# A change to a kernel

A Trainium2 kernel in Tile. Each change is traced through the code before it is run; then its result is given, and at the end why.

## The inputs

From the reference program:

~~~python
D_MODEL = 1024
BATCH = 1
SEQ = 512
DEPTH = 2
GROUP_WIDTH = D_MODEL // 4
MIX_WIDTH = 4 * GROUP_WIDTH
FOX_HEADS = 4
FOX_HEAD_DIM = GROUP_WIDTH // FOX_HEADS
Q_BLOCK = 128
GLA_HEADS = 4
GLA_DV = GROUP_WIDTH // GLA_HEADS
GLA_DK = GLA_DV // 2
GLA_GATE_RANK = 16
GLA_GATE_TAU = 16.0
GLA_CHUNK = 64
MLA_HEADS = 4
MLA_NOPE_DIM = 64
MLA_ROPE_DIM = 32
MLA_V_DIM = GROUP_WIDTH // MLA_HEADS
MLA_Q_LORA = 256
MLA_KV_LORA = 128
ROPE_THETA = 10000.0
SSM_D_INNER = GROUP_WIDTH
SSM_HEAD_DIM = 64
SSM_HEADS = SSM_D_INNER // SSM_HEAD_DIM
SSM_GROUPS = 2
SSM_STATE = 128
SSM_CONV = 4
SSM_CHUNK = 128
SSM_CONV_DIM = SSM_D_INNER + 2 * SSM_GROUPS * SSM_STATE
FFN_HIDDEN = -(-8 * D_MODEL // (3 * 256)) * 256
EPS = 1e-6
IN_COLS = sum(IN_SPLITS)
kernel_name = "hybrid_fox_gla_mla_ssd_block"
~~~

The reference program's inputs, by name, type and shape:

~~~text
x: float32 [1, 512, 1024]
positions: int32 [1, 512]
norm1: float32 [2, 1024]
w_in: float32 [2, 1024, 3000]
fox_f_bias: float32 [2, 4]
gla_gate_w2: float32 [2, 16, 128]
gla_gate_b: float32 [2, 128]
gla_out_norm: float32 [2, 64]
mla_q_norm: float32 [2, 256]
mla_w_uq: float32 [2, 256, 384]
mla_kv_norm: float32 [2, 128]
mla_w_ukv: float32 [2, 128, 512]
ssm_conv_w: float32 [2, 4, 768]
ssm_conv_b: float32 [2, 768]
ssm_dt_bias: float32 [2, 4]
ssm_A_log: float32 [2, 4]
ssm_D: float32 [2, 4]
ssm_norm: float32 [2, 256]
w_out: float32 [2, 1024, 1024]
norm2: float32 [2, 1024]
w_gate: float32 [2, 1024, 2816]
w_up: float32 [2, 1024, 2816]
w_down: float32 [2, 2816, 1024]
final_norm: float32 [1024]
~~~

## The kernel

This version passes the check below. Parts that the changes do not touch are left out, as marked.

~~~python
import numpy as np
import concourse.bass as bass
import concourse.tile as tile
from concourse import mybir
AF = mybir.ActivationFunctionType
ALU = mybir.AluOpType
F32 = mybir.dt.float32
F32R = mybir.dt.float32r
I32 = mybir.dt.int32
PSUM = bass.MemoryType.PSUM
P = 128
T = 512
NB = T // P
D = 1024
KC = D // P
HID = 2816
HC = HID // P
EPS = 1e-6
FQ, FK, FV, FF = 0, 256, 512, 768
GQ, GK, GV, GR, GG = 772, 900, 1028, 1284, 1540
MCQ, MCKV, MKR = 1556, 1812, 1940
SZ, SXBC, SDT = 1972, 2228, 2996
NEG = -1.0e30
TAU = 16.0
AHEAD = 2
LOOKAHEAD = 2
RATE_F, RATE_M = 2, 2
FRONT_COLS = (GR, GR + 128, SZ, SZ + 128) + tuple(SXBC + 128 * j for j in range(6))
RINGS = dict(a=8, b=8, l=8, m=4, gv=2, fv=2, gg=1, gq=1, as_=3, at=2, g=5, f=6)
ACT_SET = "natural_log_exp_and_others"
HID_PARTS = ((0, 8), (8, 15), (15, 22))
def on_pool(i):
    return False
def _rope_inv():
    return np.float32(10000.0) ** (-(np.arange(16, dtype=np.float32) / np.float32(16.0)))
def _consts():
    c = np.zeros((P, 2), np.float32)
    d = np.arange(P) % 32
    c[:, 0] = _rope_inv()[d % 16]
    c[:, 1] = np.where(d < 16, -1.0, 1.0)
    return c
def _pieces():
    full = 6.283185307179586476925286766559
    rest, out = full, []
    for bits in (8, 8, 8, 24):
        m, e = np.frexp(rest)
        q = np.floor(m * 2.0 ** bits) / 2.0 ** bits * 2.0 ** e
        out.append(float(np.float32(q)))
        rest = rest - out[-1]
    return out
def trunk(tc, I, out, depth=2, dbg=None):
    nc = tc.nc
    PE, V, S, G = nc.tensor, nc.vector, nc.scalar, nc.gpsimd
    def blk(i, n=P):
        return slice(i * n, (i + 1) * n)
    from contextlib import ExitStack
    with ExitStack() as es:
        pool = lambda name, bufs=1, **k: es.enter_context(tc.tile_pool(name=name, bufs=bufs, **k))
        cp = pool("const")
        xp = pool("resid")
        ap = pool("act", bufs=8)
        wp = pool("weights", bufs=3)
        sp = pool("small", bufs=1)
        mp = pool("mix", bufs=1)
        pj = pool("psum_proj", bufs=2, space=PSUM)
        pm = pool("psum_mix", bufs=4, space=PSUM)
        pa = pool("psum_acc", bufs=2, space=PSUM)
        def ps_proj(name):
            return pj.tile([P, T], F32, tag="pj", name=name)
        def ps_mix(name):
            return pm.tile([P, T], F32, tag="pm", name=name)
        def ps_acc(name):
            return pa.tile([P, T], F32, tag="pa", name=name)
        def tmp(tag, name, cols=T, dt=F32, parts=P):
            return mp.tile([parts, cols], dt, tag=tag, bufs=RINGS[tag], name=name)
        ones = cp.tile([P, P], F32, name="ones")
        V.memset(ones, 1.0)
        onec = ones[:, 0:1]
        ident = cp.tile([P, P], F32, name="ident")
        G.affine_select(ident, ones, pattern=[[-1, P]], compare_op=ALU.is_equal, fill=0.0, base=0,
                        channel_multiplier=1)
        tri = cp.tile([P, P], F32, name="tri")
        G.affine_select(tri, ones, pattern=[[1, P]], compare_op=ALU.is_ge, fill=0.0, base=0,
                        channel_multiplier=-1)
        zeros = tmp("f", "zeros", P)
        V.memset(zeros, 0.0)
        maskT = cp.tile([P, P], F32, name="maskT")
        G.affine_select(maskT, zeros, pattern=[[1, P]], compare_op=ALU.is_ge, fill=NEG, base=0,
                        channel_multiplier=-1)
        maskA = cp.tile([P, T], F32, name="maskA")
# ... lines 91 to 93 left out
        ones_h = cp.tile([P, P], F32, name="ones_h")
# ... lines 95 to 97 left out
        gmask = cp.tile([P, 64], I32, name="gmask")
        for half in range(2):
            V.tensor_copy(gmask[blk(half, 64)], tri[blk(half, 64), blk(half, 64)])
        restart = cp.tile([P, 8, 64], F32, name="restart")
        V.memset(restart, 1.0)
        V.memset(restart[:, :, 0:1], 0.0)
        sel = cp.tile([40, 4, P], F32R, name="sel")
        for h in range(4):
            V.tensor_tensor(sel[:, h, :], ident[0:40, 4 + h:5 + h].broadcast_to((40, P)),
                            ident[0:40, 36 + h:37 + h].broadcast_to((40, P)), op=ALU.add)
        S.preload_act_table_set(ACT_SET)
        xb = []
        for b in range(NB):
            xb.append([])
            for half in range(2):
                t = tmp("a", f"x_{b}_{half}")
                nc.sync.dma_start(t, I["x"][0, blk(b), blk(half, T)])
                xb[b].append(t)
        prow = tmp("f", "prow", P)
        V.memset(prow, 0.0)
        for src, r0, n in (("norm1", 0, 16), ("norm2", 16, 16)):
            nc.scalar.dma_start(prow[r0:r0 + n, :], I[src].rearrange("l (k p) -> (l k) p", p=P))
        nc.scalar.dma_start(prow[32:80, :], I["ssm_conv_w"].rearrange("l t (k p) -> (l t k) p", p=P))
        nc.scalar.dma_start(prow[80:92, :], I["ssm_conv_b"].rearrange("l (k p) -> (l k) p", p=P))
# ... lines 122 to 125 left out
        nc.scalar.dma_start(prow[104:112, :], I["final_norm"].rearrange("(k p) -> k p", p=P))
        for half in range(2):
            nc.scalar.dma_start(prow[112:114, blk(half, 64)], I["gla_out_norm"])
        bc = cp.tile([P, 2, 16], F32, name="bc")
        for i, nm in enumerate(("fox_f_bias", "ssm_dt_bias", "ssm_A_log", "ssm_D")):
            nc.gpsimd.dma_start(bc[:, :, 4 * i:4 * i + 4], I[nm].unsqueeze(0).broadcast_to((P, 2, 4)))
        posi = tmp("g", "posi", T, I32)
        nc.gpsimd.dma_start(posi, I["positions"].broadcast_to((P, T)))
        rc = cp.tile([P, 2], F32, name="rc")
        nc.gpsimd.dma_start(rc, I["rope_const"])
        pps = ps_mix("pps")
        PE.transpose(pps[:, 0:P], prow, ident)
        pc = cp.tile([P, P], F32, name="pc")
        V.tensor_copy(pc, pps[:, 0:P])
        col = lambda i: pc[:, i:i + 1]
        dcol = cp.tile([P, 2, 2], F32, name="dcol")
        for c in range(2):
# ... lines 143 to 145 left out
        gsgn = cp.tile([P, 8], F32, name="gsgn")
        V.memset(gsgn[:, 0:4], -1.0)
        V.memset(gsgn[:, 4:8], 1.0)
        gbias = cp.tile([P, 2, 8], F32, name="gbias")
        gfac = cp.tile([P, 2, 8], F32, name="gfac")
        V.tensor_tensor(gbias, bc[:, :, 0:8], gsgn.unsqueeze(1).broadcast_to((P, 2, 8)), op=ALU.mult)
        V.memset(gfac, -1.0)
        S.activation(gfac[:, :, 4:8], bc[:, :, 8:12], AF.Exp)
        V.tensor_scalar(gfac[:, :, 4:8], gfac[:, :, 4:8], -1.0, None, op0=ALU.mult)
        cs = cp.tile([P, T], F32, name="cs")
        def rope_tables():
            ang, kk, ab = tmp("g", "ang"), tmp("g", "kk"), tmp("g", "ab")
            V.tensor_copy(ang, posi)
            V.tensor_scalar(ang, ang, rc[:, 0:1], None, op0=ALU.mult)
            V.tensor_scalar(kk, ang, float(1.0 / (2.0 * np.pi)), 12582912.0, op0=ALU.mult, op1=ALU.add)
            V.tensor_scalar(kk, kk, -12582912.0, None, op0=ALU.add)
            for c in _pieces():
                V.scalar_tensor_tensor(ang, kk, -c, ang, op0=ALU.mult, op1=ALU.add)
            pi = float(np.nextafter(np.float32(np.pi), np.float32(0)))
            V.tensor_scalar(ang, ang, pi, -pi, op0=ALU.min, op1=ALU.max)
            V.scalar_tensor_tensor(ab, ang, -1.0, ang, op0=ALU.mult, op1=ALU.max)
            V.tensor_scalar(ab, ab, -1.0, float(np.pi / 2), op0=ALU.mult, op1=ALU.add)
            S.activation(cs[64:96], ab[64:96], AF.Sin)
            S.activation(cs[96:128], ang[96:128], AF.Sin)
            V.tensor_scalar(cs[96:128], cs[96:128], rc[96:128, 1:2], None, op0=ALU.mult)
            V.memset(cs[0:64], 1.0)
        class Weights:
            def __init__(self):
                self.queue, self.ready, self.n = [], [], 0
            def add(self, load, nk, ncol, pack=None):
                self.queue.append((load, nk, ncol, pack))
            def fetch(self):
                load, nk, ncol, pack = self.queue.pop(0)
                i, n = self.n, nk * ncol
                self.n += 1
                raw = wp.tile([P, 1024], F32, tag="wr", name=f"wr{i}")
                load(raw[:, :n].rearrange("p (k c) -> p k c", k=nk), raw)
                h = wp.tile([P, 1024], F32R, tag="wh", name=f"wh{i}")
                lo = wp.tile([P, 1024], F32R, tag="wl", name=f"wl{i}")
                if pack is None:
                    S.copy(h[:, :n], raw[:, :n])
                    E = G if on_pool(i) else V
                    E.tensor_tensor(lo[:, :n], raw[:, :n], h.bitcast(F32)[:, :n], op=ALU.subtract)
                else:
                    for dst, src in pack:
                        S.copy(dst(h), src(raw))
                        V.tensor_tensor(dst(lo), src(raw), dst(h.bitcast(F32)), op=ALU.subtract)
                    nk, ncol = pack_shape[nk, ncol]
                    n = nk * ncol
                self.ready.append(tuple(t[:, :n].rearrange("p (k c) -> p k c", k=nk) for t in (h, lo)))
            def get(self):
                while self.queue and len(self.ready) < AHEAD + 1:
                    self.fetch()
                return self.ready.pop(0)
        W = Weights()
        pack_shape = {(2, 384): (2, 512), (1, 512): (1, 512)}
        def add_block(*srcs):
            nk = sum(s.shape[0] for s in srcs) // P
            def load(v, raw):
                k = 0
                for s in srcs:
                    n = s.shape[0] // P
                    nc.sync.dma_start(v[:, k:k + n, :], s.rearrange("(k p) c -> p k c", p=P))
                    k += n
            W.add(load, nk, srcs[0].shape[1])
        def add_small(l):
            def load(v, raw):
                G.memset(raw, 0.0)
                w = I["w_in"][l].rearrange("(k p) c -> p k c", p=P)
                for dst, src, n in ((0, FF, 4), (4, SDT, 4), (32, GG, 16), (64, MKR, 32), (96, MKR + 16, 16),
                                    (112, MKR, 16)):
                    nc.sync.dma_start(v[:, :, dst:dst + n], w[:, :, src:src + n])
            W.add(load, KC, P)
        def add_mla(l):
            v8 = lambda t, n: t[:, :8 * n].rearrange("p (k c) -> p k c", k=8)
            cut = lambda a, n, w: (lambda t: v8(t, w)[:, :, a:a + n])
            W.add(lambda v, raw: nc.sync.dma_start(v, I["mla_w_uq"][l].rearrange("(k p) c -> p k c", p=P)), 2, 384,
                  [(cut(d0, n, 128), cut(s0, n, 96)) for d0, s0, n in ((0, 0, 96), (96, 80, 16), (112, 64, 16))])
            dst = lambda i: (lambda t: t[:, blk(i, 256)].rearrange("p (h c) -> p h c", h=4))
            src = lambda i: (lambda t: t[:, :512].rearrange("p (h c) -> p h c", h=4)[:, :, blk(i, 64)])
            W.add(lambda v, raw: nc.sync.dma_start(raw[:, :512], I["mla_w_ukv"][l]), 1, 512,
                  [(dst(i), src(i)) for i in range(2)])
        def layer_weights(l):
            win, wout = I["w_in"][l], I["w_out"][l]
            cols = lambda c0: add_block(win[:, c0:c0 + P])
            add_small(l)
            for c0 in FRONT_COLS + (GQ, GK):
                cols(c0)
            tok = lambda c0: (add_block(win[0:512, c0:c0 + 256]), add_block(win[512:1024, c0:c0 + 256]))
            tok(GV)
            for c0 in (MCKV, MCQ, MCQ + P, FK, FQ):
                cols(c0)
            tok(FV)
            cols(FK + P)
            cols(FQ + P)
            add_mla(l)
            for i in range(4):
                add_block(wout[768:1024, blk(i, 256)], wout[256:512, blk(i, 256)])
            for r0 in (0, 512):
                for i in range(2):
                    add_block(wout[r0:r0 + 256, blk(i, 512)])
            for j0, j1 in HID_PARTS:
                for j in range(j0, j1):
                    add_block(I["w_gate"][l][:, blk(j)])
                    add_block(I["w_up"][l][:, blk(j)])
                for m in range(KC):
                    add_block(I["w_down"][l, j0 * P:j1 * P, blk(m)])
        for l in range(depth):
            layer_weights(l)
        def prod(ps, w, act, c0=0):
            wh, wl = w
            n = len(act)
            for k, (ah, al) in enumerate(act):
                PE.matmul(ps, lhsT=wh[:, k, c0:c0 + P], rhs=ah, start=k == 0, stop=False)
                PE.matmul(ps, lhsT=wl[:, k, c0:c0 + P], rhs=ah, start=False, stop=False)
                PE.matmul(ps, lhsT=wh[:, k, c0:c0 + P], rhs=al, start=False, stop=k == n - 1)
        def prod_tok(ps, parts, b):
            n = len(parts)
            for k, ((ah, al), wh, wl) in enumerate(parts):
                PE.matmul(ps, lhsT=ah[:, blk(b)], rhs=wh, start=k == 0, stop=False)
                PE.matmul(ps, lhsT=ah[:, blk(b)], rhs=wl, start=False, stop=False)
                PE.matmul(ps, lhsT=al[:, blk(b)], rhs=wh, start=False, stop=k == n - 1)
        def rsqrt(ps, n, tag, name, r=None):
            v, t = tmp(tag, f"{name}v"), tmp(tag, f"{name}t")
            r = tmp(tag, f"{name}r") if r is None else r
            V.tensor_scalar(v, ps, 1.0 / n, EPS, op0=ALU.mult, op1=ALU.add)
            S.activation(t, v, AF.Ln)
            S.activation(r, t, AF.Exp, scale=-0.5)
            S.activation(t, r, AF.Square)
            V.scalar_tensor_tensor(v, t, -0.5, v, op0=ALU.mult, op1=ALU.mult)
            V.scalar_tensor_tensor(r, v, 1.5, r, op0=ALU.add, op1=ALU.mult)
            return r
        class Norm:
            def __init__(self, g0, name, final=False):
                self.g0, self.name, self.final, self.act = g0, name, final, []
            def chunk(self, k):
                name, g = self.name, col(self.g0 + k)
                ah = ap.tile([P, T], F32 if self.final else F32R, tag="ah", name=f"{name}h{k}")
                S.activation(ah, xT[k], AF.Copy, scale=g)
                if not self.final:
                    al = ap.tile([P, T], F32R, tag="al", name=f"{name}l{k}")
                    V.scalar_tensor_tensor(al, xT[k], g, ah.bitcast(F32), op0=ALU.mult, op1=ALU.subtract)
                    ah = (ah, al)
                self.act.append(ah)
                if k == 0:
                    self.acc = sp.tile([P, T], F32, tag="nacc", name=f"{name}acc")
                    S.activation(self.acc, xT[k], AF.Square)
                else:
                    sq = tmp("f", f"{name}q{k}")
                    S.activation(sq, xT[k], AF.Square)
                    G.tensor_tensor(self.acc, self.acc, sq, op=ALU.add)
            def finish(self):
                ps = ps_mix(f"{self.name}ms")
                PE.matmul(ps, lhsT=ones, rhs=self.acc, start=True, stop=True)
                r = sp.tile([P, T], F32, tag="rn", name=f"{self.name}r")
                return self.act, rsqrt(ps, D, "f", self.name, r)
        def token_column(r, name):
            pr = ps_mix(f"{name}p")
            for b in range(NB):
                PE.matmul(pr[:, b:b + 1], lhsT=r[0:1, blk(b)], rhs=onec[0:1], start=True, stop=True)
            c = sp.tile([P, 4], F32, tag="rcol", name=name)
            V.tensor_copy(c, pr[:, 0:4])
            return c
        def mix_tile(name):
            return tmp("m", f"{name}mix")
        def mix_operand(src, name):
            h = ap.tile([P, T], F32R, tag="ah", name=f"{name}mh")
            lo = ap.tile([P, T], F32R, tag="al", name=f"{name}ml")
            S.copy(h, src)
            V.tensor_tensor(lo, src, h.bitcast(F32), op=ALU.subtract)
            return h, lo
        def joint_gates(l, sm, res):
            ps = ps_mix(f"jg{l}")
            for b in range(NB):
                PE.transpose(ps[:, 8 * b:8 * b + 8], sm[0:8, blk(b)], ident[0:8, 0:8])
            j = lambda nm: sp.tile([P, 4, 8], F32, tag=f"j{nm}", name=f"j{nm}{l}")
            f2 = lambda t: t.rearrange("p b c -> p (b c)")
            bcast = lambda t: t.unsqueeze(1).broadcast_to((P, 4, 8))
            y, e, s, s2, p, spl, a, csum, tot = (j(n) for n in ("y", "e", "s", "q", "p", "sp", "a", "cs", "tot"))
            V.tensor_tensor(y, ps[:, 0:32].rearrange("p (b c) -> p b c", b=4), bcast(gsgn), op=ALU.mult)
            V.tensor_tensor(y, y, bcast(gbias[:, l, :]), op=ALU.add)
            V.scalar_tensor_tensor(e, y, -1.0, y, op0=ALU.mult, op1=ALU.max)
            S.activation(e, e, AF.Exp, scale=-1.0)
            V.tensor_scalar(s, e, 2.0, None, op0=ALU.add)
            V.reciprocal(s, s)
            V.tensor_tensor(s, e, s, op=ALU.mult)
            V.tensor_tensor(s2, s, s, op=ALU.mult)
            V.tensor_scalar(p, s2, 2.0 / 17, None, op0=ALU.mult)
            for k in range(7, 0, -1):
                V.scalar_tensor_tensor(p, p, 2.0 / (2 * k + 1), s2, op0=ALU.add, op1=ALU.mult)
            V.scalar_tensor_tensor(p, p, 2.0, s, op0=ALU.add, op1=ALU.mult)
            V.scalar_tensor_tensor(spl, y, 0.0, p, op0=ALU.max, op1=ALU.add)
            V.tensor_tensor(a, spl, bcast(gfac[:, l, :]), op=ALU.mult)
            yield
            pc_ = ps_mix(f"jc{l}")
            PE.matmul(pc_[:, 0:32], lhsT=tri, rhs=f2(a), start=True, stop=True)
            PE.matmul(pc_[:, 32:64], lhsT=ones, rhs=f2(a), start=True, stop=True)
            V.tensor_copy(f2(csum), pc_[:, 0:32])
            V.tensor_copy(f2(tot), pc_[:, 32:64])
            pre = sp.tile([P, 3, 4], F32, tag="jpre", name=f"jpre{l}")
            V.tensor_copy(pre[:, 0, :], tot[:, 0, 0:4])
            for b in (1, 2):
                V.tensor_tensor(pre[:, b, :], pre[:, b - 1, :], tot[:, b, 0:4], op=ALU.add)
            V.tensor_tensor(csum[:, 1:4, 0:4], csum[:, 1:4, 0:4], pre, op=ALU.add)
            yield
            pr = ps_mix(f"jr{l}")
            for b in range(NB):
                PE.transpose(pr[0:8, blk(b)], csum[:, b, :], ident)
            rows = sm[0:8]
            S.copy(rows, pr[0:8, :])
            rr = sp.tile([40, T], F32R, tag="jrr", name=f"jrr{l}")
            V.memset(rr.bitcast(F32), 0.0)
            V.tensor_copy(rr[0:8], rows)
            V.tensor_tensor(rr[32:40], rows, rr.bitcast(F32)[0:8], op=ALU.subtract)
            ncs = sp.tile([P, 4, 4], F32, tag="jn", name=f"jn{l}")
            V.tensor_scalar(ncs, csum[:, :, 4:8], -1.0, None, op0=ALU.mult)
            dec = sp.tile([P, 4, 4], F32, tag="jd", name=f"jd{l}")
            V.tensor_tensor(dec, ncs, tot[:, :, 4:8], op=ALU.add)
            res.update(rows=rows, rr=rr, spl=spl, ncs=ncs, dec=dec, tot=tot)
        def ssm(l, fr, g_, res):
# ... lines 366 to 369 left out
            etot = sp.tile([P, 4, 4], F32, tag="jet", name=f"jet{l}")
# ... lines 371 to 443 left out
        def gla_gate(l, sm, res):
            w2 = sp.tile([48, P], F32, tag="w2", name=f"w2{l}")
            nc.gpsimd.dma_start(w2[32:48], I["gla_gate_w2"][l])
            pg = ps_mix(f"gg{l}")
            PE.matmul(pg, lhsT=w2[32:48], rhs=sm[32:48, :], start=True, stop=True)
            b2 = col(92 + l)
            mn, e = tmp("g", f"gmn{l}"), tmp("g", f"ge{l}")
            V.tensor_scalar(mn, pg, b2, 0.0, op0=ALU.add, op1=ALU.min)
            S.activation(e, pg, AF.Abs, bias=b2)
            S.activation(e, e, AF.Exp, scale=-1.0)
            S.activation(e, e, AF.Ln, bias=onec)
            G.tensor_tensor(mn, mn, e, op=ALU.subtract)
            yield
            Gc = tmp("gg", f"gG{l}")
            V.tensor_tensor_scan(Gc, restart.rearrange("p c t -> p (c t)"), mn, 0.0, op0=ALU.mult, op1=ALU.add)
            res.append(Gc)
        def gla(l, q, k, v, rg, Gc, res):
# ... lines 461 to 469 left out
            eg = sp.tile([P, 8], F32, tag="geg", name=f"geg{l}")
# ... lines 471 to 487 left out
            def roles(h):
                qs, ks = (tmp("b", f"{nm}{l}_{h}", parts=96) for nm in ("gqs", "gks"))
                a = 32 * h
                first = lambda t, a: c8(t[a:a + 32])[:, :, 0:32]
                second = lambda t, a: c8(t[a:a + 32])[:, :, 32:64]
                for t, src, ed, half in ((qs, q, eqd, second), (ks, k, ekd, first)):
                    G.memset(t, 0.0)
                    V.tensor_tensor(half(t, 0), half(src, a), half(e32, a), op=ALU.mult)
                    V.tensor_tensor(first(t, 32), first(src, a), first(ed, a), op=ALU.mult)
                    V.tensor_tensor(second(t, 64), second(src, a), second(ed, a), op=ALU.mult)
                return qs, ks
            st = [None]
            for c in range(7):
# ... lines 501 to 505 left out
                s = mp.tile([P, 64], F32, tag=f"gst{c}", name=f"gst{l}_{c}")
# ... lines 507 to 548 left out
        def attention(l, nm, kd, qh, kh, v, res):
            def front(h, qb):
                n, u = (qb + 1) * P, f"{nm}{l}_{h}_{qb}"
                ps = ps_mix(f"s{u}")
                PE.matmul(ps[:, :n], lhsT=qh[h][:kd, blk(qb)], rhs=kh[h][:kd, :n], start=True, stop=True)
                s = tmp("as_", f"as{u}")
                mx = sp.tile([P, 2], F32, tag="amx", bufs=8, name=f"mx{u}")
                V.tensor_tensor_reduce(s[:, :n], ps[:, :n], maskA[:, T - n:], 1.0, 3.0e38, ALU.add, ALU.min,
                                       accum_out=mx[:, 0:1])
                S.activation(s[:, :n], s[:, :n], AF.Exp, scale=-1.0, bias=mx[:, 0:1], accum_out=mx[:, 1:2])
                V.reciprocal(mx[:, 1:2], mx[:, 1:2])
                V.tensor_scalar(s[:, :n], s[:, :n], mx[:, 1:2], None, op0=ALU.mult)
                return s
            def back(h, qb, s, o):
                n, u = (qb + 1) * P, f"{nm}{l}_{h}_{qb}"
                pt = ps_mix(f"pt{u}")
                for kb in range(qb + 1):
                    PE.transpose(pt[:, blk(kb)], s[:, blk(kb)], ident)
                t = tmp("at", f"at{u}")
                S.copy(t[:, :n], pt[:, :n])
                for kb in range(qb + 1):
                    PE.matmul(o[blk(h % 2, 64), blk(qb)], lhsT=v[kb // 2][:, blk(4 * (kb % 2) + h, 64)],
                              rhs=t[:, blk(kb)], start=False, stop=kb == qb, skip_group_check=True)
            blocks = [(h, qb) for h in range(4) for qb in range(NB)]
            o, held = None, []
            for i in range(len(blocks) + LOOKAHEAD):
                if i < len(blocks):
                    held.append(front(*blocks[i]))
                if i >= LOOKAHEAD:
                    h, qb = blocks[i - LOOKAHEAD]
                    if (h % 2, qb) == (0, 0):
                        o = ps_acc(f"{nm}o{l}_{h // 2}")
                        V.memset(o, 0.0)
                    back(h, qb, held.pop(0), o)
                    if (h % 2, qb) == (1, NB - 1):
                        res.append(mix_operand(o, f"{nm}{l}_{h // 2}"))
                yield
        def latents(l, cq, ckv, res):
            for nm, chunks, g0 in (("k", [ckv], 98 + l), ("q", cq, 94 + 2 * l)):
# ... lines 588 to 592 left out
                if len(sqs) == 2:
                    G.tensor_tensor(sqs[0], sqs[0], sqs[1], op=ALU.add)
                ps = ps_mix(f"mn{nm}{l}")
                PE.matmul(ps, lhsT=ones, rhs=sqs[0], start=True, stop=True)
                rn = rsqrt(ps, P * len(chunks), "f", f"mr{nm}{l}")
                parts = []
                for i, c in enumerate(chunks):
                    V.scalar_tensor_tensor(c, c, col(g0 + i), rn, op0=ALU.mult, op1=ALU.mult)
                    h = tmp("l", f"m{nm}h{l}_{i}", dt=F32R)
                    lo = tmp("l", f"m{nm}l{l}_{i}", dt=F32R)
                    S.copy(h, c)
                    V.tensor_tensor(lo, c, h.bitcast(F32), op=ALU.subtract)
                    parts.append((h, lo))
                res[nm] = parts
                yield
        class Runner:
            def __init__(self):
                self.act = []
            def start(self, gen, rate=1):
                self.act.append((gen, rate))
            def step(self):
                for item in list(self.act):
                    for _ in range(item[1]):
                        if next(item[0], self) is self:
                            self.act.remove(item)
                            break
            def drain(self, *gens):
                while any(g in [a[0] for a in self.act] for g in gens):
                    self.step()
        R = Runner()
        xT = [xp.tile([P, T], F32, name=f"xT{k}") for k in range(KC)]
        norm = Norm(0, "n1_0")
        for k in range(KC):
            ps = ps_proj(f"xt_{k}")
            for b in range(NB):
                PE.transpose(ps[:, blk(b)], xb[b][k // 4][:, blk(k % 4)], ident)
            if k % 2:
                S.copy(xT[k], ps)
            else:
                V.tensor_copy(xT[k], ps)
            norm.chunk(k)
        for l in range(depth):
            act, r = norm.finish()
            ps = ps_proj(f"sm{l}")
            prod(ps, W.get(), act)
            sm = sp.tile([P, T], F32, tag="sm", name=f"sm{l}")
            V.tensor_tensor(sm, ps, r, op=ALU.mult)
            gates = {}
            R.start(joint_gates(l, sm, gates))
            R.step()
            rcol = token_column(r, f"rcol{l}")
            rg, fr = [], []
            for j in range(10):
                ps = ps_proj(f"ft{l}_{j}")
                prod(ps, W.get(), act)
                a = tmp("f", f"fa{l}_{j}")
                if j < 4:
                    V.tensor_tensor(a, ps, r, op=ALU.mult)
                else:
                    c = tmp("f", f"cv{l}_{j}")
                    V.tensor_tensor(c, ps, r, op=ALU.mult)
                    wc = lambda t: col(32 + l * 24 + t * 6 + j - 4)
                    S.activation(a, c, AF.Identity, scale=wc(3), bias=col(80 + l * 6 + j - 4))
                    for n in (1, 2, 3):
                        V.scalar_tensor_tensor(a[:, n:], c[:, :T - n], wc(3 - n), a[:, n:], op0=ALU.mult, op1=ALU.add)
                o = tmp("b" if j < 2 else "a", f"fo{l}_{j}")
                silu = S.activation(o, a, AF.Silu)
                (rg if j < 2 else fr).append(o)
                if l == 0 and j == 1:
                    rope_tables()
                R.step()
            with tc.issue_after(silu.ins):
                S.preload_act_table_set(ACT_SET)
            mix_a = {"s": [], "g": []}
            Gl = []
            R.start(gla_gate(l, sm, Gl))
            R.start(ssm(l, fr, gates, mix_a["s"]), 2)
            R.step()
            def plain(tag, name, scale=1.0):
                ps = ps_proj(f"{name}{l}")
                prod(ps, W.get(), act)
                t = tmp(tag, f"{name}t{l}")
                V.scalar_tensor_tensor(t, ps, scale, r, op0=ALU.mult, op1=ALU.mult)
                R.step()
                return t
            def tokens(tag):
                v = [tmp(tag, f"{tag}{l}_{i}") for i in range(2)]
                ws = [W.get(), W.get()]
                parts = [(act[k], ws[k // 4][0][:, k % 4, :], ws[k // 4][1][:, k % 4, :]) for k in range(KC)]
                for b in range(NB):
                    ps = ps_proj(f"{tag}p{l}_{b}")[:, 0:256]
                    prod_tok(ps, parts, b)
                    S.activation(v[b // 2][:, blk(b % 2, 256)], ps, AF.Copy, scale=rcol[:, b:b + 1])
                    if b % 2:
                        R.step()
                return v
            gq = plain("b", "gq", 32.0 ** -0.5)
            gk = plain("b", "gk")
            gv = tokens("gv")
            R.start(gla(l, gq, gk, gv, rg, Gl[0], mix_a["g"]), 2)
            ckv = plain("f", "mckv")
            cq = [plain("f", f"mcq{c}") for c in range(2)]
# ... lines 695 to 719 left out
            for hd in range(4):
# ... lines 721 to 723 left out
                V.scalar_tensor_tensor(t, ps, -(96.0 ** -0.5), cs, op0=ALU.mult, op1=ALU.mult)
                mqh.append(t)
                if hd % 2:
                    R.step()
            wk = W.get()
            mkh = [tmp("b", f"mkh{l}_{hd}") for hd in range(4)]
            for c in range(2):
                ps = ps_proj(f"uk{l}_{c}")
                prod(ps, wk, lat["k"], c0=c * P)
                S.copy(mkh[2 * c][0:64], ps[0:64])
                last = V.tensor_copy(mkh[2 * c + 1][0:64], ps[64:128])
            R.step()
            x, x2 = tmp("f", f"mrx{l}"), tmp("f", f"mrx2{l}")
            V.tensor_tensor(x[64:128], sm[64:128], cs[64:128], op=ALU.mult)
            S.copy(x2[64:96], x[96:128])
            with tc.issue_after(last.ins):
                V.tensor_tensor(mkh[0][64:96], x[64:96], x2[64:96], op=ALU.add)
            V.tensor_copy(mkh[0][96:128], mkh[0][64:96])
            for hd in range(1, 4):
                V.tensor_copy(mkh[hd][64:128], mkh[0][64:128])
            mv = [tmp("l", f"mv{l}_{i}") for i in range(2)]
            for b in range(NB):
                ps = ps_proj(f"uv{l}_{b}")[:, 0:256]
                prod_tok(ps, [(lat["k"][0], wk[0][:, 0, 256:512], wk[1][:, 0, 256:512])], b)
                S.copy(mv[b // 2][:, blk(b % 2, 256)], ps)
            R.step()
            g_m = attention(l, "m", P, mqh, mkh, mv, mix_m)
            R.start(g_m, RATE_M)
            norm = Norm(16 + l * 8, f"n2_{l}")
            ops = [mix_operand(t, f"mo{l}_{i}") for i, t in enumerate(mix_a["s"] + mix_a["g"])]
            for i in range(4):
                w = W.get()
                for c in range(2):
                    m = 2 * i + c
                    ps = ps_proj(f"oa{l}_{m}")
                    prod(ps, w, ops, c0=c * P)
                    V.tensor_tensor(xT[m], xT[m], ps, op=ALU.add)
                    R.step()
            for nm, ops in (("f", mix_f), ("m", mix_m)):
                if nm == "m":
                    R.drain(g_m)
                for i in range(2):
                    w = W.get()
                    for c in range(4):
                        m = 4 * i + c
                        ps = ps_proj(f"o{nm}{l}_{m}")
                        prod(ps, w, ops, c0=c * P)
                        V.tensor_tensor(xT[m], xT[m], ps, op=ALU.add)
                        R.step()
                        if nm == "m":
                            norm.chunk(m)
            act, r = norm.finish()
            last_layer = l == depth - 1
            norm = Norm(104, "nf", final=True) if last_layer else Norm((l + 1) * 8, f"n1_{l + 1}")
            for j0, j1 in HID_PARTS:
                us = []
                for j in range(j0, j1):
                    pg = ps_proj(f"g{l}_{j}")
                    prod(pg, W.get(), act)
                    t, s = tmp("f", f"ft{l}_{j}"), tmp("f", f"fs{l}_{j}")
                    V.tensor_tensor(t, pg, r, op=ALU.mult)
                    silu = S.activation(s, t, AF.Silu)
                    G.tensor_tensor(s, s, r, op=ALU.mult)
                    pu = ps_proj(f"u{l}_{j}")
                    prod(pu, W.get(), act)
                    V.tensor_tensor(t, pu, s, op=ALU.mult)
                    uh = tmp("a", f"uh{l}_{j}", dt=F32R)
                    ul = tmp("b", f"ul{l}_{j}", dt=F32R)
                    S.copy(uh, t)
                    V.tensor_tensor(ul, t, uh.bitcast(F32), op=ALU.subtract)
                    us.append((uh, ul))
                if j1 == HC:
                    with tc.issue_after(silu.ins):
                        S.preload_act_table_set(ACT_SET)
                for m in range(KC):
                    ps = ps_proj(f"d{l}_{j0}_{m}")
                    prod(ps, W.get(), us)
                    V.tensor_tensor(xT[m], xT[m], ps, op=ALU.add)
                    if j1 == HC:
                        norm.chunk(m)
        xg, r = norm.finish()
        rcol = token_column(r, "frcol")
        for b in range(NB):
            for half in range(2):
                ps = ps_proj(f"fo{b}_{half}")
                for k in range(4):
                    PE.transpose(ps[:, blk(k)], xg[4 * half + k][:, blk(b)], ident)
                o = tmp("g", f"foo{b}_{half}")
                if half:
                    V.tensor_scalar(o, ps, rcol[:, b:b + 1], None, op0=ALU.mult)
                else:
                    S.activation(o, ps, AF.Copy, scale=rcol[:, b:b + 1])
                nc.sync.dma_start(out[0, blk(b), half * 512:half * 512 + 512], o)
_INS = ["x", "positions", "norm1", "w_in", "fox_f_bias", "gla_gate_w2", "gla_gate_b", "gla_out_norm",
        "mla_q_norm", "mla_w_uq", "mla_kv_norm", "mla_w_ukv", "ssm_conv_w", "ssm_conv_b", "ssm_dt_bias",
        "ssm_A_log", "ssm_D", "ssm_norm", "w_out", "norm2", "w_gate", "w_up", "w_down", "final_norm"]
def kernel(**inputs):
    import concourse.bacc as bacc
    from concourse.bass_utils import run_bass_kernel_spmd
    nc = bacc.Bacc("TRN2", target_bir_lowering=False, num_devices=1)
    arrays = {f"in_{n}_dram": np.ascontiguousarray(inputs[n]) for n in _INS}
    arrays["in_rope_const_dram"] = _consts()
    I = {}
    for n in _INS + ["rope_const"]:
        a = arrays[f"in_{n}_dram"]
        I[n] = nc.dram_tensor(f"in_{n}_dram", a.shape, mybir.dt.from_np(a.dtype), kind="ExternalInput").ap()
    out = nc.dram_tensor("out_0_dram", (1, T, D), F32, kind="ExternalOutput").ap()
    with tile.TileContext(nc) as tc:
        trunk(tc, I, out)
    r = run_bass_kernel_spmd(nc, [arrays], core_ids=[0])
    return r.results[0]["out_0_dram"]
~~~

## The check

Each version is built for the chip and then run in the instruction-level simulator with its race detector on. The run must end, and the outputs must be finite and agree with the reference within bounds. A version can fail by a data race, a semaphore race, a deadlock, NaN or inf, wrong values, a read of memory that it has not written, or a refusal by the build. The simulator fills memory that was never written with NaN and refuses most reads of bytes that still belong to an earlier tile. Tile gives a tile its slot at its first write; tiles of one tag take their slots in the order in which the code first writes them, while other ready work may be reordered; a deadlock over slots is found when the kernel is built.

## Change 1, to the kernel above

~~~diff
--- before.py
+++ after.py
@@ -62,6 +62,7 @@
         wp = pool("weights", bufs=3)
         sp = pool("small", bufs=1)
         mp = pool("mix", bufs=1)
+        dp = pool("dram", space=bass.MemoryType.DRAM)
         pj = pool("psum_proj", bufs=2, space=PSUM)
         pm = pool("psum_mix", bufs=4, space=PSUM)
         pa = pool("psum_acc", bufs=2, space=PSUM)
@@ -106,13 +107,12 @@
             V.tensor_tensor(sel[:, h, :], ident[0:40, 4 + h:5 + h].broadcast_to((40, P)),
                             ident[0:40, 36 + h:37 + h].broadcast_to((40, P)), op=ALU.add)
         S.preload_act_table_set(ACT_SET)
-        xb = []
-        for b in range(NB):
-            xb.append([])
-            for half in range(2):
+        xb = [[], []]
+        for half in range(2):
+            for b in range(NB):
                 t = tmp("a", f"x_{b}_{half}")
                 nc.sync.dma_start(t, I["x"][0, blk(b), blk(half, T)])
-                xb[b].append(t)
+                xb[half].append(t)
         prow = tmp("f", "prow", P)
         V.memset(prow, 0.0)
         for src, r0, n in (("norm1", 0, 16), ("norm2", 16, 16)):
@@ -129,10 +129,7 @@
         bc = cp.tile([P, 2, 16], F32, name="bc")
         for i, nm in enumerate(("fox_f_bias", "ssm_dt_bias", "ssm_A_log", "ssm_D")):
             nc.gpsimd.dma_start(bc[:, :, 4 * i:4 * i + 4], I[nm].unsqueeze(0).broadcast_to((P, 2, 4)))
-        posi = tmp("g", "posi", T, I32)
-        nc.gpsimd.dma_start(posi, I["positions"].broadcast_to((P, T)))
         rc = cp.tile([P, 2], F32, name="rc")
-        nc.gpsimd.dma_start(rc, I["rope_const"])
         pps = ps_mix("pps")
         PE.transpose(pps[:, 0:P], prow, ident)
         pc = cp.tile([P, P], F32, name="pc")
@@ -155,6 +152,9 @@
         cs = cp.tile([P, T], F32, name="cs")
         def rope_tables():
             ang, kk, ab = tmp("g", "ang"), tmp("g", "kk"), tmp("g", "ab")
+            posi = tmp("g", "posi", T, I32)
+            nc.gpsimd.dma_start(posi, I["positions"].broadcast_to((P, T)))
+            nc.gpsimd.dma_start(rc, I["rope_const"])
             V.tensor_copy(ang, posi)
             V.tensor_scalar(ang, ang, rc[:, 0:1], None, op0=ALU.mult)
             V.tensor_scalar(kk, ang, float(1.0 / (2.0 * np.pi)), 12582912.0, op0=ALU.mult, op1=ALU.add)
@@ -193,9 +193,11 @@
                     nk, ncol = pack_shape[nk, ncol]
                     n = nk * ncol
                 self.ready.append(tuple(t[:, :n].rearrange("p (k c) -> p k c", k=nk) for t in (h, lo)))
+            def prefetch(self, n):
+                while self.queue and len(self.ready) < n:
+                    self.fetch()
             def get(self):
-                while self.queue and len(self.ready) < AHEAD + 1:
-                    self.fetch()
+                self.prefetch(AHEAD + 1)
                 return self.ready.pop(0)
         W = Weights()
         pack_shape = {(2, 384): (2, 512), (1, 512): (1, 512)}
@@ -228,8 +230,9 @@
         def layer_weights(l):
             win, wout = I["w_in"][l], I["w_out"][l]
             cols = lambda c0: add_block(win[:, c0:c0 + P])
+            cols(FRONT_COLS[0])
             add_small(l)
-            for c0 in FRONT_COLS + (GQ, GK):
+            for c0 in FRONT_COLS[1:] + (GQ, GK):
                 cols(c0)
             tok = lambda c0: (add_block(win[0:512, c0:c0 + 256]), add_block(win[512:1024, c0:c0 + 256]))
             tok(GV)
@@ -258,7 +261,8 @@
             for k, (ah, al) in enumerate(act):
                 PE.matmul(ps, lhsT=wh[:, k, c0:c0 + P], rhs=ah, start=k == 0, stop=False)
                 PE.matmul(ps, lhsT=wl[:, k, c0:c0 + P], rhs=ah, start=False, stop=False)
-                PE.matmul(ps, lhsT=wh[:, k, c0:c0 + P], rhs=al, start=False, stop=k == n - 1)
+                last = PE.matmul(ps, lhsT=wh[:, k, c0:c0 + P], rhs=al, start=False, stop=k == n - 1)
+            return last
         def prod_tok(ps, parts, b):
             n = len(parts)
             for k, ((ah, al), wh, wl) in enumerate(parts):
@@ -276,36 +280,36 @@
             V.scalar_tensor_tensor(r, v, 1.5, r, op0=ALU.add, op1=ALU.mult)
             return r
         class Norm:
-            def __init__(self, g0, name, final=False):
-                self.g0, self.name, self.final, self.act = g0, name, final, []
+            def __init__(self, g0, name, on_pe=False):
+                self.g0, self.name, self.on_pe, self.act = g0, name, on_pe, []
             def chunk(self, k):
                 name, g = self.name, col(self.g0 + k)
-                ah = ap.tile([P, T], F32 if self.final else F32R, tag="ah", name=f"{name}h{k}")
+                ah = ap.tile([P, T], F32R, tag="ah", name=f"{name}h{k}")
+                al = ap.tile([P, T], F32R, tag="al", name=f"{name}l{k}")
                 S.activation(ah, xT[k], AF.Copy, scale=g)
-                if not self.final:
-                    al = ap.tile([P, T], F32R, tag="al", name=f"{name}l{k}")
-                    V.scalar_tensor_tensor(al, xT[k], g, ah.bitcast(F32), op0=ALU.mult, op1=ALU.subtract)
-                    ah = (ah, al)
-                self.act.append(ah)
-                if k == 0:
-                    self.acc = sp.tile([P, T], F32, tag="nacc", name=f"{name}acc")
+                V.scalar_tensor_tensor(al, xT[k], g, ah.bitcast(F32), op0=ALU.mult, op1=ALU.subtract)
+                self.act.append((ah, al))
+                self.square(k)
+            def square(self, k):
+                if self.on_pe:
+                    sq = tmp("f", f"{self.name}q{k}")
+                    G.tensor_tensor(sq, xT[k], xT[k], op=ALU.mult)
+                    if k == 0:
+                        self.ps = ps_mix(f"{self.name}ms")
+                    PE.matmul(self.ps, lhsT=ones, rhs=sq, start=k == 0, stop=k == KC - 1)
+                elif k == 0:
+                    self.acc = sp.tile([P, T], F32, tag="nacc", name=f"{self.name}acc")
                     S.activation(self.acc, xT[k], AF.Square)
                 else:
-                    sq = tmp("f", f"{name}q{k}")
+                    sq = tmp("f", f"{self.name}q{k}")
                     S.activation(sq, xT[k], AF.Square)
-                    G.tensor_tensor(self.acc, self.acc, sq, op=ALU.add)
-            def finish(self):
-                ps = ps_mix(f"{self.name}ms")
-                PE.matmul(ps, lhsT=ones, rhs=self.acc, start=True, stop=True)
-                r = sp.tile([P, T], F32, tag="rn", name=f"{self.name}r")
-                return self.act, rsqrt(ps, D, "f", self.name, r)
-        def token_column(r, name):
-            pr = ps_mix(f"{name}p")
-            for b in range(NB):
-                PE.matmul(pr[:, b:b + 1], lhsT=r[0:1, blk(b)], rhs=onec[0:1], start=True, stop=True)
-            c = sp.tile([P, 4], F32, tag="rcol", name=name)
-            V.tensor_copy(c, pr[:, 0:4])
-            return c
+                    (V if k == KC - 1 else G).tensor_tensor(self.acc, self.acc, sq, op=ALU.add)
+            def factor(self, after):
+                if not self.on_pe:
+                    self.ps = ps_mix(f"{self.name}ms")
+                    with tc.issue_after(after.ins):
+                        PE.matmul(self.ps, lhsT=ones, rhs=self.acc, start=True, stop=True)
+                return rsqrt(self.ps, D, "f", self.name, sp.tile([P, T], F32, tag="rn", name=f"{self.name}r"))
         def mix_tile(name):
             return tmp("m", f"{name}mix")
         def mix_operand(src, name):
@@ -621,30 +625,33 @@
                     self.step()
         R = Runner()
         xT = [xp.tile([P, T], F32, name=f"xT{k}") for k in range(KC)]
-        norm = Norm(0, "n1_0")
+        W.prefetch(2)
+        norm = Norm(0, "n1_0", on_pe=True)
         for k in range(KC):
             ps = ps_proj(f"xt_{k}")
             for b in range(NB):
-                PE.transpose(ps[:, blk(b)], xb[b][k // 4][:, blk(k % 4)], ident)
-            if k % 2:
-                S.copy(xT[k], ps)
-            else:
-                V.tensor_copy(xT[k], ps)
+                PE.transpose(ps[:, blk(b)], xb[k // 4][b][:, blk(k % 4)], ident)
+            V.tensor_copy(xT[k], ps)
             norm.chunk(k)
         for l in range(depth):
-            act, r = norm.finish()
+            act = norm.act
+            ps0 = ps_mix(f"ft{l}_0")
+            r = norm.factor(prod(ps0, W.get(), act))
+            rd = dp.tile([1, T], F32, tag="rd", name=f"rd{l}")
+            nc.gpsimd.dma_start(rd, r[0:1])
+            rcol = sp.tile([P, 4], F32, tag="rcol", name=f"rcol{l}")
+            nc.gpsimd.dma_start(rcol, rd.rearrange("o (b p) -> p (o b)", p=P))
             ps = ps_proj(f"sm{l}")
             prod(ps, W.get(), act)
             sm = sp.tile([P, T], F32, tag="sm", name=f"sm{l}")
             V.tensor_tensor(sm, ps, r, op=ALU.mult)
             gates = {}
             R.start(joint_gates(l, sm, gates))
-            R.step()
-            rcol = token_column(r, f"rcol{l}")
             rg, fr = [], []
             for j in range(10):
-                ps = ps_proj(f"ft{l}_{j}")
-                prod(ps, W.get(), act)
+                ps = ps_proj(f"ft{l}_{j}") if j else ps0
+                if j:
+                    prod(ps, W.get(), act)
                 a = tmp("f", f"fa{l}_{j}")
                 if j < 4:
                     V.tensor_tensor(a, ps, r, op=ALU.mult)
@@ -665,8 +672,14 @@
                 S.preload_act_table_set(ACT_SET)
             mix_a = {"s": [], "g": []}
             Gl = []
-            R.start(gla_gate(l, sm, Gl))
-            R.start(ssm(l, fr, gates, mix_a["s"]), 2)
+            def behind(gen):
+                for i in range(99):
+                    with tc.issue_after(silu.ins):
+                        if next(gen, gen) is gen:
+                            return
+                    yield
+            R.start(behind(gla_gate(l, sm, Gl)))
+            R.start(behind(ssm(l, fr, gates, mix_a["s"])), 2)
             R.step()
             def plain(tag, name, scale=1.0):
                 ps = ps_proj(f"{name}{l}")
@@ -749,7 +762,7 @@
             R.step()
             g_m = attention(l, "m", P, mqh, mkh, mv, mix_m)
             R.start(g_m, RATE_M)
-            norm = Norm(16 + l * 8, f"n2_{l}")
+            norm2 = Norm(16 + l * 8, f"n2_{l}")
             ops = [mix_operand(t, f"mo{l}_{i}") for i, t in enumerate(mix_a["s"] + mix_a["g"])]
             for i in range(4):
                 w = W.get()
@@ -771,24 +784,26 @@
                         V.tensor_tensor(xT[m], xT[m], ps, op=ALU.add)
                         R.step()
                         if nm == "m":
-                            norm.chunk(m)
-            act, r = norm.finish()
+                            norm2.chunk(m)
+            act = norm2.act
             last_layer = l == depth - 1
-            norm = Norm(104, "nf", final=True) if last_layer else Norm((l + 1) * 8, f"n1_{l + 1}")
+            norm = None if last_layer else Norm((l + 1) * 8, f"n1_{l + 1}")
+            n2, r = norm2, None
             for j0, j1 in HID_PARTS:
                 us = []
                 for j in range(j0, j1):
                     pg = ps_proj(f"g{l}_{j}")
-                    prod(pg, W.get(), act)
+                    last = prod(pg, W.get(), act)
+                    if r is None:
+                        r = n2.factor(last)
                     t, s = tmp("f", f"ft{l}_{j}"), tmp("f", f"fs{l}_{j}")
                     V.tensor_tensor(t, pg, r, op=ALU.mult)
                     silu = S.activation(s, t, AF.Silu)
                     G.tensor_tensor(s, s, r, op=ALU.mult)
-                    pu = ps_proj(f"u{l}_{j}")
+                    pu = ps_mix(f"u{l}_{j}")
                     prod(pu, W.get(), act)
                     V.tensor_tensor(t, pu, s, op=ALU.mult)
-                    uh = tmp("a", f"uh{l}_{j}", dt=F32R)
-                    ul = tmp("b", f"ul{l}_{j}", dt=F32R)
+                    uh, ul = tmp("a", f"uh{l}_{j}", dt=F32R), tmp("b", f"ul{l}_{j}", dt=F32R)
                     S.copy(uh, t)
                     V.tensor_tensor(ul, t, uh.bitcast(F32), op=ALU.subtract)
                     us.append((uh, ul))
@@ -799,21 +814,43 @@
                     ps = ps_proj(f"d{l}_{j0}_{m}")
                     prod(ps, W.get(), us)
                     V.tensor_tensor(xT[m], xT[m], ps, op=ALU.add)
-                    if j1 == HC:
+                    if j1 < HC:
+                        continue
+                    if not last_layer:
                         norm.chunk(m)
-        xg, r = norm.finish()
-        rcol = token_column(r, "frcol")
+                        continue
+                    if m == 0:
+                        fin = Norm(104, "nf")
+                        outs = [[ps_mix(f"fo{b}_0") for b in range(NB)], [ps_acc(f"fo{b}_1") for b in range(2)]]
+                    xg = ap.tile([P, T], F32, tag="ah", name=f"xg{m}")
+                    V.tensor_scalar(xg, xT[m], col(104 + m), None, op0=ALU.mult)
+                    fin.act.append(xg)
+                    fin.square(m)
+                    for b, ps in enumerate(outs[m // 4]):
+                        PE.transpose(ps[:, blk(m % 4)], xg[:, blk(b)], ident)
+        ps = ps_proj("fms")
         for b in range(NB):
-            for half in range(2):
-                ps = ps_proj(f"fo{b}_{half}")
-                for k in range(4):
-                    PE.transpose(ps[:, blk(k)], xg[4 * half + k][:, blk(b)], ident)
+            PE.matmul(ps[:, b:b + 1], lhsT=fin.acc[:, blk(b)], rhs=onec, start=True, stop=True)
+        v, t, rcol = (sp.tile([P, 4], F32, name=f"f{n}") for n in "vtr")
+        V.tensor_scalar(v, ps[:, 0:4], 1.0 / D, EPS, op0=ALU.mult, op1=ALU.add)
+        S.activation(t, v, AF.Ln)
+        S.activation(rcol, t, AF.Exp, scale=-0.5)
+        V.tensor_tensor(t, rcol, rcol, op=ALU.mult)
+        V.scalar_tensor_tensor(v, t, -0.5, v, op0=ALU.mult, op1=ALU.mult)
+        V.scalar_tensor_tensor(rcol, v, 1.5, rcol, op0=ALU.add, op1=ALU.mult)
+        for b in (2, 3):
+            ps = ps_proj(f"fo{b}_1")
+            for k in range(4):
+                PE.transpose(ps[:, blk(k)], fin.act[4 + k][:, blk(b)], ident)
+            outs[1].append(ps)
+        for half in range(2):
+            for b in range(NB):
                 o = tmp("g", f"foo{b}_{half}")
-                if half:
-                    V.tensor_scalar(o, ps, rcol[:, b:b + 1], None, op0=ALU.mult)
+                if b % 2:
+                    V.tensor_scalar(o, outs[half][b], rcol[:, b:b + 1], None, op0=ALU.mult)
                 else:
-                    S.activation(o, ps, AF.Copy, scale=rcol[:, b:b + 1])
-                nc.sync.dma_start(out[0, blk(b), half * 512:half * 512 + 512], o)
+                    S.activation(o, outs[half][b], AF.Copy, scale=rcol[:, b:b + 1])
+                nc.sync.dma_start(out[0, blk(b), blk(half, T)], o)
 _INS = ["x", "positions", "norm1", "w_in", "fox_f_bias", "gla_gate_w2", "gla_gate_b", "gla_out_norm",
         "mla_q_norm", "mla_w_uq", "mla_kv_norm", "mla_w_ukv", "ssm_conv_w", "ssm_conv_b", "ssm_dt_bias",
         "ssm_A_log", "ssm_D", "ssm_norm", "w_out", "norm2", "w_gate", "w_up", "w_down", "final_norm"]
~~~

### Trace

1. The diff, hunk by hunk.
 - Hunk 1: DRAM pool `dp`, one buffer.
 - Hunk 2: `xb` is grouped by half. Tag `a`, eight tiles.
 - Hunks 3, 4: the `posi` (tag `g`) and `rc` loads move into `rope_tables`.
 - Hunk 5: `prefetch` splits out of `get`. Tags `wr`, `wh`, `wl`.
 - Hunk 6: the `FRONT_COLS[0]` weight is queued before `add_small`.
 - Hunk 7: `prod` returns its last matmul.
 - Hunk 8: `Norm` gains `square` and `factor`; `finish` and `token_column` go.
 - Hunk 9: the first norm sums on TensorE. `ps0` sits in `pm`. `rcol` goes through DRAM tile `rd`. One `R.step()` is removed.
 - Hunk 10: `behind` wraps two generators.
 - Hunks 11, 12: `norm2`, a late `factor`, and `pu` in `pm`.
 - Hunk 13: the final transposes join the last down-projection. Six banks hold them, two more come from `pj`, and a four-column inverse root replaces the wide one.

2. Input layout. `xb = [[], []]`, and `half` is the outer loop. `xb[half][b]` holds token block b, columns `half*512..`. The read `xb[k // 4][b][:, blk(k % 4)]` gives, for k=0, half 0, columns 0..127. k=5 gives half 1, columns 128..255, feature 640. k=7 ends at 1023. Eight tiles fit the eight slots of `a`.

3. Moved loads. Is `rc` or `posi` read before it is written? The printed readers are `V.tensor_copy(ang, posi)`, `rc[:, 0:1]` and `rc[96:128, 1:2]`, all after the DMAs inside `rope_tables`. The lines that fill `dcol` are left out; nothing printed there reads `rc`. Tag `g` sees first writes posi, ang, kk, ab: four tiles in five slots. `cs` is made at l=0, j=1, ahead of its printed uses in the MLA part.

4. Weight order. The queue now begins FRONT_COLS[0], small, FRONT_COLS[1], and so on. Consumption is `ps0` (first get), `sm` (second get), then j=1..9 because of `if j:`. These match, also for l=1. Slots: `W.prefetch(2)` makes loads 0 and 1. The first get makes load 2 and pops 0. The second makes load 3, which reuses slot 0; its only reader is the `ps0` product already written above it. That product waits on `act` alone, so no cycle arises. The prefetched ScalarE and VectorE splits wait only on DMAs and the Pool memset.

5. First norm on TensorE. `sq` is written by GpSimd from SBUF `xT[k]` twice, which is legal. The matmuls run start at k=0, stop at k=7, into one `pm` bank. Other groups open meanwhile are `xt_k` transposes in `pj`. Could another start flag clear this bank's written bits? A live tile owns its bank, so no. With `ones` as the stationary operand every partition gets the full sum, as before. `factor` skips its matmul for `on_pe`, and `rsqrt` reads the finished bank.

6. `ps0` and four `pm` slots at l=1. First writes: ft1_0, then n1_1ms, then jg1. Readers: `rsqrt` reads ms at once, and j=0 reads ps0 through `V.tensor_tensor(a, ps, r)`. The first `R.step()` now comes after that reader. Is any slot awaited by its own releaser? `r` needs ms, and ms needs `acc` and an order edge on the last matmul of ps0. That matmul needs only `act` and weights. No loop. With the removed step, `joint_gates` still needs three steps for its three sections and a return on the fourth. The j loop supplies ten, so `gates` is filled before `ssm` starts.

7. `rcol` via DRAM. `nc.gpsimd.dma_start(rd, r[0:1])` writes 512 floats; the second DMA reads `rd.rearrange("o (b p) -> p (o b)", p=P)`. Element (p, b) is rd[128b+p], equal to the old `pr[p, b]`. With o of size 1 the group (o b) has single step 128, count 4. Is the read held for the write? The Trainium skill's DMA page says that two DMAs on one queue are not ordered and only the completion semaphore is. `rd` is a pool tile with a tracked write and read, so that wait is generated. The last dimension is strided in DRAM, giving 512 short descriptors: slow, far below any limit stated. `rcol` is first read in `tokens`.

8. `behind`. `next(gen, gen)` returns None on a yield and `gen` at exhaustion, then `return` ends it, and the Runner's default test removes it. Does 99 cut a generator short? `gla_gate` has one yield. `ssm` is partly left out; at rate 2 it must be done before `mix_a["s"]` is used, and the printed steps from its start to there are few tens. The edge goes from later-traced ScalarE instructions to an already traced `silu`, so it points backwards. `silu` is rebound only in the FFN, after these generators have fed `ops`.

9. FFN. `last = prod(...)`, then `n2.factor(last)` for j=0 only. `r` is None until then, set before `V.tensor_tensor(t, pg, r)`. Tag `rn` has one slot: the new `r` is first written by the Exp, after the n1 factor's last printed reads, in the front and plain projections. Tag `nacc`: the next norm's chunk 0 comes in the third part, after the n2 matmul. `pg` in `pj` and `pu` in `pm` are each read in the same trip. At l=0 `norm.act` takes `ah` slots once gate/up products are all written; down products use `us`.

10. Final block, last layer, third part. At m=0, four `pm` tiles and two `pa` tiles are requested. Earlier `pm` users (u1_21 and before) and attention accumulators are all consumed above. `xg` takes tag `ah`, eight tiles for eight slots, freed as in step 9. m=0..3 transpose four blocks into `outs[0]`; m=4..7 transpose b=0,1 into `outs[1]`. Columns `blk(m % 4)` are all filled. Transposes accumulate nothing, so clearing bits does no harm.

11. Tail slots in `pj` (two): fms, fo2_1, fo3_1. The third needs a slot released by d1_15_7 or fms. fms is released by `V.tensor_scalar(v, ps[:, 0:4], ...)`, written before those transposes and independent of them. No deadlock. `fin.act[4 + k]` keeps feature chunks 4..7 alive.

12. Tail arithmetic. `lhsT=fin.acc[:, blk(b)]` with `rhs=onec` gives [128,1], the sum over partitions per token; four columns, each a single-matmul group. v=mean+EPS, rcol≈v^-0.5, t=rcol², v=-0.5·t·v, rcol=(v+1.5)·rcol: the same Newton step as `rsqrt`. `xg` carries gain `col(104 + m)`. Outputs use `outs[half][b]` and `blk(half, T)`, matching the old slice. The three tiles named fv, ft, fr take distinct slots, as the `xT{k}` names do in a one-buffer pool, and add a few dozen bytes.

13. Weighing. No fault was found. The riskiest new access is the `rd` write and transposed read through DRAM, closed by the tracked tile dependency and matching index (step 7). Next are the six held banks at the tail, closed by fms being read before the third `pj` tile. The version is expected to pass.

Verdict before the run: it passes the check (chance of passing: 86 in 100).

### Result

The version passed the check.

## Why change 1 passed

A near version deadlocked:

~~~text
DeadlockException: Deadlock detected!
Tile mo0_0_2274 (needed by I-2275, InstMemset from kernel.py::585) is waiting for a slot of tag 'pa' of pool 'psum_acc' (bufs=2); all of that tag's slots are held by fo0_0_1882, fo0_1_2113.
Tile f0_0mh_2070 (needed by I-2072, InstTensorCopy from kernel.py::318) is waiting for a slot of tag 'ah' of pool 'act' (bufs=8); all of that tag's slots are held by n1_0h0_203, n1_0h1_217, n1_0h2_230, n1_0h3_243, n1_0h4_256, n1_0h5_269, n1_0h6_282, n1_0h7_295.
Tile wh29_2299 (needed by I-2301, InstTensorCopy from kernel.py::186) is waiting for a slot of tag 'wh' of pool 'weights' (bufs=3); all of that tag's slots are held by wh26_1907, wh27_2014, wh28_2154.
[cut]
~~~

From that version to this one:

~~~diff
--- before.py
+++ after.py
@@ -786,5 +786,5 @@
                         if nm == "m":
                             norm2.chunk(m)
-            act = norm.act
+            act = norm2.act
             last_layer = l == depth - 1
             norm = None if last_layer else Norm((l + 1) * 8, f"n1_{l + 1}")
~~~

The easiest place to break is the handover between two norms. The change splits the second one off as `norm2`, fills it with `norm2.chunk(m)`, and feeds the FFN through `act = norm2.act`. With that line, the last reads of the eight `n1_0h` tiles are the front, plain, token, `fkh` and `fqh` projections. All of these are written before the second norm's chunks, so the slots of tag `ah` come free for the mix operands and then for `norm2`.

The near version wrote `act = norm.act`. At l=0, `norm` is still `n1_0`, so the FFN products became late readers of `n1_0h0` to `n1_0h7`. Its message shows those eight tiles holding every `ah` slot while `f0_0mh`, from `mix_operand`, waits. The copies out of `fo0_0` and `fo0_1` then cannot finish, so `mo0_0` waits for a `pa` slot. `wh29` waits as well, because `wh26` to `wh28` are held. The FFN weights come later in the same queue, so the reads that would free `ah` likely never become ready.

The rule comes from the message and the slot model: a tile keeps its slot until its last use, and when all of a tag's slots are held, the first write of a later tile of that tag waits for one to come free. The build stopped there, so the near version gave no program. The passing version's chip behaviour is not run.

The trace in hindsight. The forecast was right, but no step tests `act = norm2.act`. Step 9 comes nearest, with `ah` freed after the gate/up products, and takes the source of `act` for granted.

False: step 4, splits "wait only on DMAs and the Pool memset": the VectorE split also reads `h` from `S.copy`. Step 6, "a return on the fourth": `joint_gates` has two yields and ends on the third call. Step 6, "needs only `act` and weights": `ps0` also needs a `pm` slot. Step 8, "rebound only in the FFN": each front trip rebinds `silu` too. Step 4, "waits on `act` alone": the `ps0` product also waits on its weight splits and a `pm` slot. Step 4, "its only reader": the VectorE split also reads the first `wh` tile. Step 11, "`d1_15_7` or fms": with `fms` and `fo2_1` in the two slots, `fo3_1` needs the slot of `fms`.

The 99-step bound in step 8 rests on `ssm`, partly left out; the separate slots for fv, ft and fr in step 12 were argued by analogy. The result settles both for this build and simulator run.

To carry over. When a change splits one reused object into two names, check which object each later reader takes; a stale name can keep a full ring of slots alive past the tiles that must reuse it.
